# A change to a kernel

A Trainium2 kernel in raw Bass. Each change is traced through the code before it is run; then its result is given, and at the end why.

## The inputs

From the reference program:

~~~python
D_MODEL = 2048
BATCH = 1
SEQ = 256
DEPTH = 2
DEC_BATCH = 8
DEC_SEQ = 8
PAST_LEN = 256
PAGE_SIZE = 128
N_A_LAYERS = DEPTH // 2
N_B_LAYERS = DEPTH - N_A_LAYERS
POOL_WINDOWS = (2, 4, 8, 16)
N_POOL_GROUPS = len(POOL_WINDOWS)
POOL_GROUP_DIM = D_MODEL // N_POOL_GROUPS
POOL_BUF = max(POOL_WINDOWS) - 1
HEAD_DIM = 128
N_HEADS = D_MODEL // HEAD_DIM
N_KV_HEADS = 4
GQA_GROUP = N_HEADS // N_KV_HEADS
N_BRANCH = 3
CMP_BLOCK = 32
CMP_STRIDE = 16
CMP_HIDDEN = HEAD_DIM
SLC_BLOCK = 64
N_SELECT = 16
WINDOW = 512
WIN_QBLOCK = 128
SEL_QBLOCK = 16
N_BUCKETS = 32
MAX_DISTANCE = 128
D_FF = -(-8 * D_MODEL // (3 * 256)) * 256
RMS_EPS = 1e-6
SEL_BIG = 1e3
NEG_INF = -1e30
kernel_name = 'yoco_pool_nsa_decoder_step'
_drawn_inputs = setup_inputs
def setup_inputs(seed: int = 0) -> dict:
    key = jax.random.key(seed)
    ks = jax.random.split(key, 24)
    f32 = jnp.float32
    n_pages = PAST_LEN // PAGE_SIZE
    n_phys = -(-5 * DEC_BATCH * n_pages // 4)
    win_buf = min(WINDOW, PAST_LEN)
    qcols = N_HEADS * HEAD_DIM + N_BRANCH * N_HEADS
    kvcols = N_BRANCH * 2 * N_KV_HEADS * HEAD_DIM
    def nrm(k, shape, scale=1.0):
        return scale * jax.random.normal(k, shape, f32)
    perm = jax.random.permutation(ks[6], n_phys)
    page_table = perm[:DEC_BATCH * n_pages].reshape(DEC_BATCH, n_pages).astype(jnp.int32)
    return {
        'x_prompt': nrm(ks[0], (BATCH, SEQ, D_MODEL)),
        'x_sample': nrm(ks[1], (DEC_BATCH, DEC_SEQ, D_MODEL)),
        'state_pool': nrm(ks[2], (N_A_LAYERS, DEC_BATCH, POOL_BUF, D_MODEL)),
        'cache_cmp_kv': nrm(ks[3], (n_phys, PAGE_SIZE, 2, N_KV_HEADS, HEAD_DIM)),
        'cache_slc_kv': nrm(ks[4], (n_phys, PAGE_SIZE, 2, N_KV_HEADS, HEAD_DIM)),
        'state_win_kv': nrm(ks[5], (DEC_BATCH, win_buf, 2, N_KV_HEADS, HEAD_DIM)),
        'page_table': page_table,
        'norms': 1.0 + nrm(ks[7], (DEPTH, 4, D_MODEL), 0.05),
        'w_pool': nrm(ks[8], (N_A_LAYERS, N_POOL_GROUPS, POOL_GROUP_DIM, POOL_GROUP_DIM), POOL_GROUP_DIM ** -0.5),
        'pool_scale': 1.0 + nrm(ks[9], (N_A_LAYERS, D_MODEL), 0.1),
        'kv_norm': 1.0 + nrm(ks[10], (D_MODEL,), 0.05),
        'w_kv': nrm(ks[11], (D_MODEL, kvcols), D_MODEL ** -0.5),
        'cmp_pos': nrm(ks[12], (2, CMP_BLOCK, HEAD_DIM), 0.1),
        'cmp_w1': nrm(ks[13], (2, CMP_BLOCK, HEAD_DIM, CMP_HIDDEN), (CMP_BLOCK * HEAD_DIM) ** -0.5),
        'cmp_b1': nrm(ks[14], (2, CMP_HIDDEN), 0.01),
        'cmp_w2': nrm(ks[15], (2, CMP_HIDDEN, HEAD_DIM), CMP_HIDDEN ** -0.5),
        'w_q': nrm(ks[16], (N_B_LAYERS, D_MODEL, qcols), D_MODEL ** -0.5),
        'w_o': nrm(ks[17], (N_B_LAYERS, N_HEADS * HEAD_DIM, D_MODEL), (N_HEADS * HEAD_DIM) ** -0.5),
        'rel_bias': nrm(ks[18], (N_BUCKETS, N_HEADS), 0.2),
        'w_ffn_in': nrm(ks[19], (DEPTH, D_MODEL, 2 * D_FF), D_MODEL ** -0.5),
        'w_ffn_out': nrm(ks[20], (DEPTH, D_FF, D_MODEL), D_FF ** -0.5),
    }
def setup_inputs(seed=0):
    import zlib
    import numpy as np
    out = dict(_drawn_inputs(seed))
    spreads = {}
    factors = {'cmp_b1': 8.0}
    for name, (base, spread) in spreads.items():
        noise = np.random.default_rng([zlib.crc32(name.encode()), seed]).standard_normal(out[name].shape)
        drawn = base * np.exp(spread * noise) if base else spread * noise
        out[name] = __import__('jax').numpy.asarray(drawn.astype(out[name].dtype))
    for name, factor in factors.items():
        out[name] = (out[name] * factor).astype(out[name].dtype)
    return out
~~~

## The kernel

This version passes the check below. Parts that the changes do not touch are left out, as marked.

~~~python
from contextlib import ExitStack
import numpy as np
import concourse.bass as bass
from concourse import mybir
F32 = mybir.dt.float32
F32R = mybir.dt.float32r
I32 = mybir.dt.int32
ALU = mybir.AluOpType
ACT = mybir.ActivationFunctionType
AX = mybir.AxisListType
P = 128
D = 2048
KT = D // P
SEQ, DB, DS = 256, 8, 8
NS = DB * DS
NT = SEQ + NS
# ... lines 17 to 23 left out
BUF = 15
EXT_P = BUF + SEQ
EXT_B = BUF + DS
EXT = EXT_P + DB * EXT_B
NG = 4
GC = KT // NG
NH, NKV, HD = 16, 4, 128
# ... lines 31 to 33 left out
CB, CS = 32, 16
NCMP = (PAST - CB) // CS + 1
NSUB = PAST // CS
NROW = (NKV - 1) * (NT // CS) + NSUB
# ... lines 38 to 40 left out
NEW = NS
PW = KT * P
PO = HQ * P
P_POOL, P_FFN0 = 0, NG
# ... lines 45 to 52 left out
C_ID, C_IM, C_HS, C_INV, C_RV = 0, 128, 192, 192 + 3 * 128, 192 + 3 * 128 + NG * NT
# ... lines 54 to 57 left out
def plan_sbuf(nc):
    lo = (nc.sbuf_base + 31) // 32 * 32
# ... lines 60 to 65 left out
    def at(name, where, shape, dt=F32, off=None):
        n = int(np.prod(shape[1:])) * 4
        start = used.get(where, 0) if off is None else off
        used[where] = start + (n + 31) // 32 * 32
        return nc.alloc_sbuf_tensor_at(name, list(shape), dt, offset=region[where] + start)
    at.used = used
# ... lines 72 to 76 left out
def rep(ap, n):
    return ap.unsqueeze(1).broadcast_to([ap.shape[0], n, ap.shape[1]])
def spread(ap, n):
    return ap.unsqueeze(2).broadcast_to([ap.shape[0], ap.shape[1], n])
def pick(ap, off, step, n, w):
    return ap[:, off:off + n * step].rearrange("p (n s) -> p n s", n=n)[:, :, 0:w]
def build(nc, x, st, gains, consts, onehot, rel, w_pool, w_in0, w_in1, w_out0, w_out1, w_kv, w_q, w_o, flips,
          cmp_data, cmp_w1, cmp_pos, cmp_b1, cmp_w2, slc_k, slc_kv, win_k, win_kv, pages,
          y_out, pool_p_out, pool_s_out, kv_out, win_out):
    at = plan_sbuf(nc)
    h = at("h", "H", [P, KT, NT])
    y = at("y", "Y", [P, KT, NT])
    qT = at("qT", "Y", [P, KT, NT], off=0)
    hid_hi = at("hid_hi", "HID", [P, HQ, NT], F32R)
    hid_lo = at("hid_lo", "HID", [P, HQ, NT], F32R)
    ext = at("ext", "HID", [P, KT, EXT], off=0)
    kvT = at("kvT", "HID", [P, N_KVT, NT], off=0)
    stP = at("stP", "HID", [P, KT, BUF], off=KT * EXT * 4)
    bias_s = at("bias_s", "HID", [P, PAST + DS], off=N_KVT * NT * 4)
    bias_n = at("bias_n", "HID", [P, 2 * DB - 1, DS])
    x_hi = at("x_hi", "X", [P, KT, NT], F32R)
    x_lo = at("x_lo", "X", [P, KT, NT], F32R)
    w_raw = at("w_raw", "RAW", [P, 2, PW])
    w_lo = at("w_lo", "LO", [P, 2, PW], F32R)
    w_hi = at("w_hi", "HI", [P, 2, PW], F32R)
    NP_ALL = DB * NPG
# ... lines 103 to 113 stand in the diff
    w1Kp = at("w1Kp", "RAW", [P, CB, P], off=0)
    w1Vp = at("w1Vp", "Z", [P, CB, P], off=0)
    crow = at("crow", "X", [NROW, 2, 2 * P], off=KT * NT * 4)
    vP = at("vP", "RAW", [P, 2, 2, NKV * HD], off=0)
    w_rawY = at("w_rawY", "Y", [P, PW], off=0)
    pastV = at("pastV", "LO", [P, 2, 2, NKV * HD], off=0)
    pastK = at("pastK", "LO", [P, 2, NKV, PAST])
    biasP = at("biasP", "HI", [P, NH, SEQ], off=0)
    SW = 832
    sc = at("sc", "Z", [P, 3, SW], off=0)
    pT = at("pT", "Z", [P, 2, 1024])
    biasSC = at("biasSC", "Z", [P, NC4], off=CB * P * 4 + 2080)
    cst = at("cst", "S", [P, C_INV])
    few = at("few", "S", [P, 8])
    rv, epsc, epsr, b1, b1e = few[:, 0:1], few[:, 1:2], few[:, 2:3], few[:, 3:5], few[:, 5:7]
    ones = at("ones", "S", [P, P])
    gn = at("gn", "S", [P, 10, KT])
    vN = at("vN", "S", [P, NKV * HD])
    norm_at = at.used["S"] - 4 * NKV * HD
    acc = at("acc", "S", [P, NT], off=norm_at)
    r = at("r", "S", [P, NT])
    root = acc
    sq = at("sq", "S", [P, 2, NT])
# ... lines 137 to 142 left out
    pos = at("pos", "S", [P, 2, CB])
# ... lines 144 to 164 left out
    bias_dram = nc.dram_tensor("bias_rows", (NH, P, NL), F32, kind="Internal").ap()
    ps = nc.alloc_psum_tensor("ps", [P, 8, 512], F32)
# ... lines 167 to 171 left out
    sem = nc.alloc_semaphore
    x_in, const_in, st_in = [sem("x_in%d" % n) for n in range(4)], sem("const_in"), sem("st_in")
    cmp_half = sem("cmp_half")
    inv_in, w1K_in, sqx_made, x_sum = sem("inv_in"), [sem("w1K_in0"), sem("w1K_in1")], sem("sqx_made"), sem("x_sum")
    gain_in, pos_in = sem("gain_in"), sem("pos_in")
    pages_in, cmpK_in = sem("pages_in"), [sem("cmpK_in0"), sem("cmpK_in1")]
    w1V_in, cmpV_in = sem("w1V_in"), [sem("cmpV_in0"), sem("cmpV_in1")]
    raw_in = [sem("raw_in0"), sem("raw_in1")]
    w1Vp_in, w1Kp_in, oh_in, trow_out = sem("w1Vp_in"), sem("w1Kp_in"), sem("oh_in"), sem("trow_out")
    row_out = sem("row_out")
    bias_in, bias_s_in = sem("bias_in"), sem("bias_s_in")
    pastK_in, pastV_in = sem("pastK_in"), sem("pastV_in")
    states_out, rows_out, win_stored, y_stored = sem("states_out"), sem("rows_out"), sem("win_stored"), sem("y_stored")
    hi_made, lo_made, tile_made = sem("hi_made"), sem("lo_made"), sem("tile_made")
    bank_read = [sem("bank_read0"), sem("bank_read1")]
    hid_hi_made, hid_made, y_zero = sem("hid_hi_made"), sem("hid_made"), sem("y_zero")
    set_made, acc_made = sem("set_made"), sem("acc_made")
    sq_made, stat_made, root_made, r_made = (sem(n) for n in ("sq_made", "stat_made",
                                                                       "root_made", "r_made"))
    yn_made, h_made, hacc_made, hg_made = sem("yn_made"), sem("h_made"), sem("hacc_made"), sem("hg_made")
    y_pool, y_dve = sem("y_pool"), sem("y_dve")
    xhi_made, x_made, x_used = sem("xhi_made"), sem("x_made"), sem("x_used")
    silu_made, sgr_made = sem("silu_made"), sem("sgr_made")
    st_set, ext_made, ext_saved = sem("st_set"), sem("ext_made"), sem("ext_saved")
    mix_made, mixhi_made, mix_ready = sem("mix_made"), sem("mixhi_made"), sem("mix_ready")
# ... lines 197 to 203 stand in the diff
    g_sum, sig_made, gates_made = sem("g_sum"), sem("sig_made"), sem("gates_made")
    s_made, s_read, max_made, exp_made, rec_made, p_made = (sem(n) for n in ("s_made", "s_read", "max_made",
                                                                             "exp_made", "rec_made", "p_made"))
    t_made, pTa_made, pTb_made, o_made, ohi_made, o_read = (sem(n) for n in ("t_made", "pTa_made", "pTb_made",
                                                                             "o_made", "ohi_made", "o_read"))
    oN_sum, oN_made = sem("oN_sum"), sem("oN_made")
    qS_made = sem("qS_made")
    dve_chain, pool_chain = sem("dve_chain"), sem("pool_chain")
# ... lines 212 to 217 left out
    def by_tokens(t, g):
        t = t[:, g * GC:(g + 1) * GC, :] if t.shape[1] == KT else t
        return t[:, :, 0:SEQ], t[:, :, SEQ:NT].rearrange("p c (b j) -> p c b j", b=DB)
    def by_positions(t, g):
        t = t[:, g * GC:(g + 1) * GC, :] if t.shape[1] == KT else t
        return t[:, :, BUF:EXT_P], t[:, :, EXT_P:EXT].rearrange("p c (b j) -> p c b j", b=DB)[:, :, :, BUF:EXT_B]
# ... lines 224 to 232 left out
    ext_s = ext[:, :, EXT_P:EXT].rearrange("p c (b j) -> p c b j", b=DB)
# ... lines 234 to 239 left out
    def _(sp):
        def panel(c, half, src, width):
# ... lines 242 to 244 left out
            sp.dma_start(w_raw[:, slot, 0:width], src).then_inc(raw_in[slot], 16)
# ... lines 246 to 251 left out
        def across(c, src, s):
            slot = (c + s) % 2
            sp.wait_ge(lo_made, c + s - 1)
            sp.dma_start(w_raw[:, slot, :].rearrange("p (n w) -> p n w", n=GC),
                         src[0:GC, :, s * GC * P:(s + 1) * GC * P].rearrange("n p w -> p n w")).then_inc(raw_in[slot], 16)
# ... lines 257 to 268 left out
                with sp.Fori(0, HQ) as i:
                    for j in range(2):
                        panel(c + j, q * (PER_Q // 2) + i, w_in[q * (2 * HQ) + i * 2 + j], PW)
                outs(q * (PER_Q // 2), q * KT)
        def page(p):
            return sp.value_load(pgs[0:1, p:p + 1], min_val=0, max_val=cmp_data.shape[1] - 1)
# ... lines 275 to 288 stand in the diff
            sp.dma_start(rowsK[1][:, p, :, :], cmp_data[0, page(half + p)]).then_inc(cmpK_in[1], 16)
        sp.wait_ge(stat_made, 1)
        sp.dma_start(w_rawX[:, :], w_pool[0]).then_inc(raw_in[0], 16)
        sp.dma_start(cst[:, :], consts[:, 0:C_INV]).then_inc(const_in, 16)
        sp.dma_start(rv[:, :], consts[:, C_RV:C_RV + 1], allow_slow_non_contiguous=True).then_inc(const_in, 16)
        sp.dma_start(b1[:, :], cmp_b1[:, :]).then_inc(const_in, 16)
# ... lines 295 to 301 left out
        sp.wait_ge(mix_made, NG)
        sp.dma_start(w1V[:, :, :], cmp_w1[1]).then_inc(w1V_in, 16)
        sp.wait_ge(mix_ready, NG)
        sp.wait_ge(states_out, 32)
        for p in range(NP_ALL):
            if p == half:
                across(P_FFN0, w_in0, 0)
                across(P_FFN0, w_in0, 1)
# ... lines 310 to 319 left out
        sp.wait_ge(bank_read[(P_Q - 1) % 2], (P_Q - 1 + TOFF) // 2 + 1)
        sp.wait_ge(bank_read[P_Q % 2], (P_Q - 2 + TOFF) // 2 + 1)
# ... lines 322 to 324 left out
        def bias_half(n):
            h0 = n * (NH // 2)
            sp.dma_start(biasP[:, bias_at(h0):bias_at(h0) + NH // 2, :],
                         bass.AP(t, h0 * P * NL + PAST + DS - 1 - P, [[NL - 1, P], [P * NL, NH // 2], [1, SEQ]])).then_inc(bias_in, 16)
# ... lines 329 to 373 left out
    def _(act):
        A = nc.scalar.activation
        def hi_split(c, half, width=PW, src=None):
            slot = c % 2
            src = w_raw[:, slot, 0:width] if src is None else src
            act.wait_ge(raw_in[slot], half * 16 + 16 * (c // 2 + 1))
            if not isinstance(half, int) or c + 2 * half >= 2:
                act.wait_ge(tile_made, tiles_before(c - 1, half))
            nc.scalar.copy(w_hi[:, slot, 0:width], src).then_inc(hi_made, 1)
        def tile_wait(c, half):
            act.wait_ge(tile_made, half * 2 + (c + TOFF + 1))
        def squares(m, src, ready, after=lambda i: None):
            for i in range(KT):
                ready(i)
                if i >= 2:
                    act.wait_ge(acc_made, KT * (m // 2) + i)
                nc.scalar.square(sq[:, i % 2, :], src[:, i, :]).then_inc(sq_made, 1)
                after(i)
# ... lines 392 to 398 left out
        def squares_pre(a, lo, hi):
            for i in range(lo, hi):
                if i >= 4:
                    act.wait_ge(hacc_made, (KT - 2) * a + i - 3)
                dst = sq[:, i % 2, :] if i >= 2 else (acc, r)[i][:, :]
                nc.scalar.square(dst, h[:, i, :]).then_inc(sq_made, 1)
        def gelu(n, c, dst):
            act.wait_ge(cmp_pre, n + 1)
            act.wait_ge(b1_made, c + 1)
            A(dst.rearrange("p (a s) -> p a s", s=NCMP), sub0[:, 0:dst.shape[1] // NCMP, 0:NCMP],
              ACT.Gelu_apprx_tanh, bias=b1e[:, c:c + 1]).then_inc(cmp_hid, 1)
        def ffn(c, m, next_width, free=lambda: None, after=lambda: None):
            def gate(half, i):
                act.wait_ge(bank_read[c % 2], half + ((c + TOFF) // 2 + 1))
                A(sg[:, :], sg[:, :], ACT.Silu).then_inc(silu_made, 1)
            def up(half, i):
                act.wait_ge(bank_read[(c + 1) % 2], half + ((c + 1 + TOFF) // 2 + 1))
                nc.scalar.copy(hid_hi[:, i, :], hb[:, :]).then_inc(hid_hi_made, 1)
# ... lines 417 to 453 left out
            def next_split(i):
                if i < KT - 2:
                    hi_split(o + i + 2, 0, PO)
                elif next_width and i == KT - 2:
                    hi_split(o + i + 2, 0, next_width)
            sqrt_table()
            squares(m, y, lambda i: act.wait_ge(bank_read[(o + i) % 2], (o + i + TOFF) // 2 + 1), next_split)
        def post_and_pre(a, m, k, g, c):
            rms_root(m)
            hi_split(c + 1, 0)
            for i in range(KT):
                act.wait_ge(h_made, KT * a + i + 1)
                x_high(k, g, i)
                A(y[:, i, :], h[:, i, :], ACT.Copy, scale=gn[:, g, i:i + 1]).then_inc(hg_made, 1)
                if i == 9:
                    hi_split(c + 2, 0)
                if i == 13:
                    hi_split(c + 3, 0)
            squares_pre(a, 0, 8)
            hi_split(c + 4, 0)
# ... lines 474 to 491 stand in the diff
            act.wait_ge(mix_made, g + 1)
            for dst, src in zip(by_tokens(x_hi, g), by_positions(ext, g)):
                last = nc.scalar.copy(dst, src)
            last.then_inc(mixhi_made, 1)
# ... lines 496 to 526 stand in the diff
        ffn(P_FFN0, 3, PW, after=lambda: gelu(1, 1, hcS[:, 1, :]))
        post_and_pre(1, 3, 1, G_KV, P_KV)
        hi_split(P_KV + 6, 0)
        hi_split(P_KV + 7, 0)
        with act.Fori(3, N_KVT // 2 - 1) as i:
            for j in range(2):
                hi_split(P_KV + 2 + j, i)
        hi_split(P_Q, 0)
# ... lines 535 to 540 left out
        hi_split(P_Q + 1, 0)
        with act.Fori(0, NH // 2 - 1) as i:
            for j in range(2):
                hi_split(P_Q + 2 + j, i)
        hi_split(P_Q + NH, 0)
        act.wait_ge(bank_read[(P_Q + NH) % 2], (P_Q + NH + TOFF) // 2 + 1)
        A(gT[:, :], gT[:, :], ACT.Sigmoid).then_inc(sig_made, 1)
        def copy_vP(n):
            act.wait_ge(vt_sum, n + 1)
            nc.scalar.copy(vP[:, n // 2, n % 2, :], ps[:, 4 + n, :]).then_inc(vt_made, 1)
# ... lines 551 to 557 left out
        nc.scalar.copy(vCP[0:NCMP, :], ps[0:NCMP, 4, :]).then_inc(vcp_made, 1)
        def exps(p):
# ... lines 560 to 563 left out
            for n, (lo, w) in enumerate(SPANS_S if is_sample(p) else SPANS_P):
                last = A(sc[:, s3, lo:lo + w], sc[:, s3, lo:lo + w], ACT.Exp, bias=neg[:, s3, n:n + 1],
                         accum_out=tot[:, s3, n:n + 1])
            last.then_inc(exp_made, 1)
        def copy_p(p):
# ... lines 569 to 571 left out
            nc.scalar.copy(pT[:, p % 2, 0:512], ps[:, 4, :]).then_inc(pTa_made, 1)
        def out_high(p):
            u, bank = unit(p), 6 + p % 2
            if u < NH:
                act.wait_ge(o_made, p + 1)
                nc.scalar.copy(x_hi[:, u, 0:SEQ], ps[:, bank, 0:SEQ]).then_inc(ohi_made, 1)
            else:
                o = SEQ + (u - NH) * DS
                act.wait_ge(oN_sum, u - NH + 1)
                nc.scalar.copy(x_hi[:, :, o:o + DS], ps[:, bank, P:2 * P].rearrange("p (h i) -> p h i", h=NH)).then_inc(ohi_made, 1)
        def page(p):
            return act.value_load(pgs[0:1, p:p + 1], min_val=0, max_val=slc_kv.shape[0] - 1)
        def out_rows(p):
            act.wait_ge(o_made, p + 1)
            nc.scalar.copy(oN[:, :], ps[:, 6 + p % 2, 0:P]).then_inc(oN_made, 1)
# ... lines 587 to 617 left out
    def _(dve):
        V = nc.vector
        chain = [0]
        def link(ins):
            chain[0] += 1
            ins.then_inc(dve_chain, 1)
            dve.wait_ge(dve_chain, chain[0])
        def lo_split(c, half, width=PW, src=None):
            slot = c % 2
            src = w_raw[:, slot, 0:width] if src is None else src
            dve.wait_ge(hi_made, half * 2 + (c + 1))
            V.tensor_tensor(w_lo[:, slot, 0:width], src,
                            w_hi[:, slot, 0:width].bitcast(F32), ALU.subtract).then_inc(lo_made, 1)
        def tile_wait(c, half):
            dve.wait_ge(tile_made, half * 2 + (c + TOFF + 1))
        def rms_recip(m, dst=r[:, :]):
            dve.wait_ge(root_made, m + 1)
            V.reciprocal(dst, root[:, :]).then_inc(r_made, 1)
            dve.wait_ge(r_made, m + 1)
        def x_low(k, g, i):
            dve.wait_ge(xhi_made, 16 * k + i + 1)
            V.scalar_tensor_tensor(out=x_lo[:, i, :], in0=h[:, i, :], scalar=gn[:, g, i:i + 1],
                                   in1=x_hi[:, i, :].bitcast(F32), op0=ALU.mult, op1=ALU.subtract).then_inc(x_made, 1)
        def post_norm(a, m, g, c):
# ... lines 642 to 644 left out
            def add(i):
                dve.wait_ge(yn_made, 16 * a + i + 1)
                V.tensor_tensor(h[:, i, :], h[:, i, :], t_add(i), ALU.add).then_inc(h_made, 1)
# ... lines 648 to 654 left out
            for i in range(KT):
                if i > lag:
                    dve.wait_ge(h_made, KT * a + i - lag)
                V.scalar_tensor_tensor(out=t_add(i), in0=y[:, i, :], scalar=gn[:, g, i:i + 1],
                                       in1=r_post(c), op0=ALU.mult, op1=ALU.mult).then_inc(yn_made, 1)
# ... lines 660 to 663 left out
            for i in range(2, KT):
                if i == 8:
                    lo_split(c + 4, 0)
                dve.wait_ge(sq_made, 16 * m + i + 1)
# ... lines 668 to 670 left out
                V.tensor_tensor(total, total, sq[:, i % 2, :], ALU.add).then_inc(hacc_made, 1)
            lo_split(c + 5, 0)
            rms_recip(m + 1)
        def last_norm(a, m, g):
# ... lines 675 to 677 left out
            def add(i):
                dve.wait_ge(yn_made, 16 * a + i + 1)
                j = mine.index(i) % 2
                V.tensor_tensor(h[:, i, :], h[:, i, :], t_add[j], ALU.add).then_inc(y_dve, 1)
            for i in range(KT):
                j = mine.index(i) % 2 if i in mine else 0
                dst = t_add[j] if i in mine else y[:, i, :]
                if i in mine and mine.index(i) >= 2:
                    dve.wait_ge(y_dve, mine.index(i) - 1)
                V.scalar_tensor_tensor(out=dst, in0=y[:, i, :], scalar=gn[:, g, i:i + 1], in1=r_post(0),
                                       op0=ALU.mult, op1=ALU.mult).then_inc(yn_made, 1)
                if i - 1 in mine:
                    add(i - 1)
# ... lines 691 to 728 stand in the diff
                (sp_, ss_), (dp_, ds_) = blocks(src), blocks(dst)
# ... lines 730 to 742 stand in the diff
            dve.wait_ge(cmp_sum, n + 1)
            if n:
                dve.wait_ge(cmp_hid, n)
            if pages_apart:
                for dst, b_ in ((sub0, bank), (sub1, bank + 1)):
                    for p in range(NPG):
                        d_ = dst[:, :, :].rearrange("p (b h) s -> p b h s", h=NKV)[:, :, :, p * 8:p * 8 + 8]
                        s_ = ps[:, b_, :].rearrange("p (b g h s) -> p b g h s", b=DB, g=NPG, h=NKV)[:, :, p, :, :]
                        last = V.tensor_copy(d_, s_)
            else:
                V.tensor_copy(sub0[:, 0:nseq, :], pick(ps[:, bank, :], 0, NT // CS, NKV, NSUB))
                last = V.tensor_copy(sub1p[:, 0:nseq, :], pick(ps[:, bank, :], P, NT // CS, NKV, NSUB))
            link(last)
# ... lines 756 to 786 stand in the diff
        post_norm(0, 1, 1, P_FFN0)
        def ffn(c, next_width, after=lambda: None):
            def pair(q19, i, w, banks=(c % 2, (c + 1) % 2), first=True, second=True):
                half = q19 + i
                n = pairs_before(c, q19, i)
                tile_wait(c, half)
                V.tensor_tensor(sg[:, :], ps[:, banks[0], 0:NT], r[:, :], ALU.mult).then_inc(bank_read[c % 2], 1)
                if first:
                    lo_split(c + 2, half, w)
                dve.wait_ge(silu_made, n)
                V.tensor_tensor(sg[:, :], sg[:, :], r[:, :], ALU.mult).then_inc(sgr_made, 1)
# ... lines 798 to 800 left out
                V.tensor_tensor(hb[:, :], sg[:, :], ps[:, banks[1], 0:NT], ALU.mult).then_inc(bank_read[(c + 1) % 2], 1)
                if second:
                    lo_split(c + 3, half, w)
                else:
                    dve.wait_ge(bank_read[(c + 1) % 2], half + ((c + 1 + TOFF) // 2 + 1))
            def pairs_before(c_, q19, i):
                base = 1 if c_ == P_FFN0 else 1 + HT
# ... lines 808 to 810 left out
            def outs(q19, w_last, n_last=2):
                o = c + 2 * HQ
                def one(j, i, n):
                    tile_wait(o + j, q19 + i)
                    V.tensor_tensor(y[:, n, :], y[:, n, :], ps[:, (o + j) % 2, 0:NT], ALU.add).then_inc(bank_read[(o + j) % 2], 1)
# ... lines 816 to 824 left out
            dve.wait_ge(y_zero, 1 if c == P_FFN0 else 2)
# ... lines 826 to 848 left out
        def scaled(c, half, dst, bank=None):
# ... lines 850 to 925 left out
        def scores_s(p):
            b, s3, a = unit(p) - NH, p % 3, 2 * (p % 2)
            W = PAST + NEW
# ... lines 929 to 968 left out
        def out_low(p):
            u, bank = unit(p), 6 + p % 2
            dve.wait_ge(ohi_made, p + 1)
            if u < NH:
                V.tensor_tensor(x_lo[:, u, 0:SEQ], ps[:, bank, 0:SEQ], x_hi[:, u, 0:SEQ].bitcast(F32),
                                ALU.subtract).then_inc(o_read, 1)
            else:
                o = SEQ + (u - NH) * DS
                V.tensor_tensor(x_lo[:, :, o:o + DS], ps[:, bank, P:2 * P].rearrange("p (h i) -> p h i", h=NH),
                                x_hi[:, :, o:o + DS].bitcast(F32), ALU.subtract).then_inc(o_read, 1)
# ... lines 979 to 993 left out
        for i in range(KT):
            dve.wait_ge(tile_made, P_WO + TOFF + i + 1)
            V.tensor_copy(y[:, i, :], ps[:, (P_WO + i) % 2, 0:NT]).then_inc(bank_read[(P_WO + i) % 2], 1)
# ... lines 997 to 1002 left out
    def _(pool):
        G = nc.gpsimd
        def add_squares(m):
            pool.wait_ge(r_made, m)
            G.memset(acc[:, :], 0.0).then_inc(acc_made, 1)
            for i in range(KT - 1):
                pool.wait_ge(sq_made, 16 * (m - 1) + i + 1)
                pool.wait_ge(acc_made, KT * (m // 2) + i + 1)
                G.tensor_tensor(acc[:, :], acc[:, :], sq[:, i % 2, :], ALU.add).then_inc(acc_made, 1)
        def x_lows(a, k):
            for i in range(KT):
                pool.wait_ge(hg_made, KT * a + i + 1)
                pool.wait_ge(xhi_made, KT * k + i + 1)
                G.tensor_tensor(x_lo[:, i, :], y[:, i, :], x_hi[:, i, :].bitcast(F32), ALU.subtract).then_inc(x_made, 1)
        def clear_y(a, k):
            pool.wait_ge(x_made, KT * (k + 1))
            G.memset(y[:, :, :], 0.0).then_inc(y_zero, 1)
        def ffn(m):
            base = a_pairs[0]
            def pair(i, before):
                pool.wait_ge(hid_hi_made, i + before + 1)
                G.tensor_tensor(hid_lo[:, i, :], hb[:, :], hid_hi[:, i, :].bitcast(F32),
                                ALU.subtract).then_inc(hid_made, 1)
# ... lines 1026 to 1029 left out
                pool.dma_start(win_out[b], win_kv[b, DS:PAST].rearrange("t c n -> t (c n)")).then_inc(win_stored, 16)
            a_pairs[0] += HT
            if m == 3:
                pool.wait_ge(cmp_pre, 2)
                pool.dma_start(oh[:, :], onehot[:, :]).then_inc(oh_in, 16)
            add_squares(m)
        a_pairs = [0]
# ... lines 1037 to 1052 stand in the diff
        ffn(3)
        x_lows(1, 1)
        pool.wait_ge(trow_made, 1)
        pool.dma_start(row_dram[:, :], trow[:, 0:NL]).then_inc(row_out, 16)
        pool.wait_ge(row_out, 16)
        for n in range(NH // 2):
            pool.wait_ge(tile_made, P_KV + TOFF + 8 + 2 * n)
            pool.dma_start(bias_dram[2 * n:2 * n + 2, :, :], rep(row_dram[2 * n:2 * n + 2, :], P)).then_inc(trow_out, 16)
        pool.wait_ge(tile_made, P_WO + TOFF)
        G.memset(bias_n[:, :, :], NEG)
        G.memset(vCP[:, :], 0.0)
        pool.wait_ge(crow_sum, 1)
        pool.wait_ge(trow_out, 16 * (NH // 2))
        G.memset(biasSC[:, :], NEG)
        G.memset(pT[:, :, 768:1024], 0.0)
        G.memset(biasC[:, :, :, :], NEG).then_inc(mask_set, 1)
        pool.wait_ge(bank_read[(P_WO - 1) % 2], (P_WO - 1 + TOFF) // 2 + 1)
        for b in range(DB):
            last = G.tensor_copy(qS[:, b, :, :], qT[:, :, SEQ + b * DS:SEQ + (b + 1) * DS])
        last.then_inc(qS_made, 1)
        for p in range(UNITS):
# ... lines 1074 to 1076 left out
            if not is_sample(p):
# ... lines 1078 to 1082 left out
                G.tensor_tensor(v, v, spread(f[:, 4:6], SEQ), ALU.mult).then_inc(p_made, 1)
            else:
                W = PAST + NEW
# ... lines 1086 to 1088 left out
                G.tensor_tensor(v, v, spread(f[:, 1:3], W), ALU.mult).then_inc(p_made, 1)
# ... lines 1090 to 1094 left out
        for i in BY_POOL:
            pool.wait_ge(yn_made, 16 * 3 + i + 1)
            G.tensor_tensor(h[:, i, :], h[:, i, :], y[:, i, :], ALU.add).then_inc(y_pool, 1)
    @block.tensor
    def _(pe):
        M = nc.tensor.matmul
        T = nc.tensor.transpose
        def tile(c, half, kt, xh, xl, ready=None, used=None):
# ... lines 1103 to 1105 left out
            else:
                pe.wait_ge(lo_made, half * 2 + (c + 1))
                pe.wait_ge(bank_read[slot], half + (c + TOFF) // 2)
            out = ps[:, slot, 0:NT]
            for k in range(kt):
# ... lines 1111 to 1115 left out
                last = M(out, wl, xh[:, k, :], start=False, stop=(k == kt - 1))
                if used and k < kt - 1:
                    last.then_inc(used, 1)
            last.then_inc(tile_made, 1)
# ... lines 1120 to 1122 left out
        def group(c, k):
            out = [ps[:, b, 0:NT] for b in group_banks(c)]
            for s in range(GC):
                slot = (c + s) % 2
                pe.wait_ge(lo_made, c + s + 1)
                for kk in range(GC):
# ... lines 1129 to 1137 left out
                    for n in range(GC):
                        last = M(out[n], at_tile(w_hi, n), x_lo[:, i, :], start=False, stop=(i == KT - 1))
                last.then_inc(tile_made, 1)
        def after_group(c, m):
# ... lines 1142 to 1145 left out
            pe.wait_ge(bank_read[c % 2], (c + 4 + TOFF) // 2 - 1)
            tile(c + 5, None, KT, x_hi, x_lo)
        def acc_sum(m):
            pe.wait_ge(acc_made, KT * (m // 2 + 1))
            M(ps[:, STAT, 0:NT], ones[:, :], acc[:, :], start=True, stop=False)
            pe.wait_ge(sq_made, KT * m)
            M(ps[:, STAT, 0:NT], ones[:, :], sq[:, (KT - 1) % 2, :], start=False, stop=True).then_inc(stat_made, 1)
        def pre_sum(m):
            pe.wait_ge(hacc_made, (KT - 2) * (m // 2))
            M(ps[:, STAT, 0:NT], ones[:, :], acc[:, :], start=True, stop=False)
            M(ps[:, STAT, 0:NT], ones[:, :], r[:, :], start=False, stop=True).then_inc(stat_made, 1)
        def x_ready(k):
            return lambda i: pe.wait_ge(x_made, 16 * k + i + 1)
        def ffn(c, k, m, hid_before):
# ... lines 1160 to 1170 left out
            with pe.Fori(3, HQ) as i:
                for j in range(2):
                    tile(c + j, i, KT, x_hi, x_lo)
            quarter(0, hid_before + HQ)
            with pe.Fori(1, NQ) as q:
                with pe.Fori(0, HQ) as i:
                    for j in range(2):
                        tile(c + j, q * (PER_Q // 2) + i, KT, x_hi, x_lo)
                quarter(q * (PER_Q // 2), q * HQ + (hid_before + HQ))
        def compress(bank, w1, rows, half, j):
# ... lines 1181 to 1208 stand in the diff
            for n in range(GC):
                t = g * GC + n
                if t >= 2:
                    pe.wait_ge(bank_read[t % 2], t // 2)
                for k in range(GC):
                    o = (n * GC + k) * P
                    wh, wl = w_hi[:, g % 2, o:o + P], w_lo[:, g % 2, o:o + P]
                    M(ps[:, t % 2, 0:NT], wh, x_hi[:, g * GC + k, :], start=(k == 0), stop=False)
                    M(ps[:, t % 2, 0:NT], wh, x_lo[:, g * GC + k, :], start=False, stop=False)
                    last = M(ps[:, t % 2, 0:NT], wl, x_hi[:, g * GC + k, :], start=False, stop=(k == GC - 1))
# ... lines 1219 to 1225 stand in the diff
            for j in range(lo, hi):
# ... lines 1227 to 1232 stand in the diff
        values(0, 20, CB)
        values(1, 0, CB).then_inc(cmp_sum, 1)
        ffn(P_FFN0, 0, 2, 0)
        acc_sum(3)
        stay_warm(18)
        group(P_KV, 1)
        after_group(P_KV, 4)
# ... lines 1240 to 1243 left out
        with pe.Fori(3, N_KVT // 2 - 1) as i:
            for j in range(2):
                tile(P_KV + j, i, KT, x_hi, x_lo)
        tile(P_Q - 2, 0, KT, x_hi, x_lo)
        tile(P_Q - 1, 0, KT, x_hi, x_lo, used=x_used)
        tile(P_Q, 0, KT, x_hi, x_lo, x_ready(2))
        tile(P_Q + 1, 0, KT, x_hi, x_lo)
        with pe.Fori(1, NH // 2) as i:
            for j in range(2):
                tile(P_Q + j, i, KT, x_hi, x_lo)
        tile(P_Q + NH, 0, KT, x_hi, x_lo)
        def crow_part(c, w1, lo, hi):
            halves = w1[:, :, :].rearrange("p (a j) f -> p a j f", a=2)
            for j in range(lo, hi):
                rows = kvT[:, c * NKV:(c + 1) * NKV, :].rearrange("p h t -> p (h t)")[:, j:j + NROW * CS - CS + 1:CS]
                last = M(ps[0:NROW, 2 + c, 0:2 * P], rows, halves[:, :, j, :], start=(j == 0), stop=(j == CS - 1))
            return last
        def turn_sums(n, c):
            pe.wait_ge(crow_made, n + 1)
            for half in range(2):
                last = T(ps[:, 2 + c, half * P:half * P + NROW], crow[:, c, half * P:(half + 1) * P],
                         ident[0:NROW, 0:NROW])
            last.then_inc(cmp_sum, 1)
        def turn_values(n):
            br, t = n // 2, n % 2
            for v in range(NKV):
                src = kvT[:, (br + 1) * 2 * NKV + NKV + v, t * P:(t + 1) * P]
                last = T(ps[:, 4 + n, v * HD:(v + 1) * HD], src, ident)
            last.then_inc(vt_sum, 1)
        pe.wait_ge(w1Vp_in, 16)
        crow_part(1, w1Vp, 0, CS).then_inc(crow_sum, 1)
# ... lines 1275 to 1280 left out
        for br in range(NBR):
            last = M(ps[:, 7, br * NS:(br + 1) * NS], cst[0:3 * NH, C_HS + br * P:C_HS + (br + 1) * P],
                     gT[0:3 * NH, SEQ:NT], start=True, stop=True)
        last.then_inc(g_sum, 1)
        crow_part(0, w1Kp, 6, CS).then_inc(crow_sum, 1)
# ... lines 1286 to 1294 left out
        def compressed_values():
            pe.wait_ge(vt_made, 1)
            for v in range(NKV):
                last = M(ps[0:NCMP, 4, v * HD:(v + 1) * HD], hcP[:, 1, v * NCMP:(v + 1) * NCMP], w2[:, 1, :],
                         start=True, stop=True)
            last.then_inc(kc_sum, 1)
        def new_values():
            pe.wait_ge(vt_made, 2)
            for br in range(2):
                for v in range(NKV):
                    src = kvT[:, (br + 1) * 2 * NKV + NKV + v, SEQ:NT]
                    last = M(ps[br * NS:(br + 1) * NS, 5, v * HD:(v + 1) * HD], src, ident, start=True, stop=True)
# ... lines 1307 to 1340 left out
        def transposes(p):
# ... lines 1342 to 1354 left out
            W = PAST + NEW
            for br in range(2):
                for t in range(2):
                    n = br * 2 + t
                    lo = 64 + br * (W + NEW) + t * P
# ... lines 1360 to 1362 left out
        def outputs(p):
            u, bank = unit(p), 6 + p % 2
# ... lines 1365 to 1429 left out
def shape_constants():
    c = np.zeros((P, C_N), np.float32)
    c[:, C_ID:C_ID + P] = np.eye(P)
    row, col = np.arange(P)[:, None], np.arange(NS)[None, :]
# ... lines 1434 to 1448 left out
def kernel(**inputs):
# ... lines 1450 to 1466 left out
    gains = np.concatenate([norms, a["pool_scale"].reshape(1, D), a["kv_norm"].reshape(1, D)])
# ... lines 1468 to 1508 left out
~~~

## The check

Each version is built for the chip and then run in the instruction-level simulator with its race detector on. The run must end, and the outputs must be finite and agree with the reference within bounds. A version can fail by a data race, a semaphore race, a deadlock, NaN or inf, wrong values, a read of memory that it has not written, or a refusal by the build. The simulator fills memory that was never written with NaN and refuses most reads of bytes that still belong to an earlier tile.

## Change 1, to the kernel above

~~~diff
--- before.py
+++ after.py
@@ -103,11 +103,14 @@
     rowsK = (at("rowsK0", "LO", [P, NP_ALL // 2, CS, 32], off=0), at("rowsK1", "RAW", [P, NP_ALL // 2, CS, 32], off=0))
     w1K = at("w1K", "Y", [P, CB, P], off=0)
     sq_all = at("sq_all", "X", [P, 4, GC * NT], off=0)
+    hg_front = at("hg_front", "HI", [P, 3 * GC, NT], off=0)
+    hg_back = at("hg_back", "X", [P, GC, NT], off=(KT + GC) * NT * 4)
     w_rawX = at("w_rawX", "X", [P, PW], off=KT // 2 * NT * 4)
     rowsV = at("rowsV", "HID", [P, NP_ALL, CS, 32], off=0)
     stS = at("stS", "X", [P, KT, DB, BUF], off=2 * KT * NT * 4 - KT * DB * BUF * 4)
     w1V = at("w1V", "Z", [P, CB, P], off=0)
     sub1 = at("sub1", "Z", [P, DB * NKV, NSUB])
+    brow = at("brow", "Z", [P, P])
     winA = at("winA", "Z", [P, GC, EXT], off=0)
     winB = at("winB", "Z", [P, GC, EXT])
     inv = at("inv", "Z", [P, NG, CS])
@@ -197,7 +200,8 @@
     cmp_sum, cmp_pre, cmp_hid, kc_sum, kc_made = (sem(n) for n in ("cmp_sum", "cmp_pre", "cmp_hid", "kc_sum",
                                                                    "kc_made"))
     crow_sum, crow_made = sem("crow_sum"), sem("crow_made")
-    b1_sum, b1_made = sem("b1_sum"), sem("b1_made")
+    brow_sum, brow_made, b1_sum, b1_made = sem("brow_sum"), sem("brow_made"), sem("b1_sum"), sem("b1_made")
+    hgx_made = sem("hgx_made")
     tab_made, trow_sum, trow_made, mask_set, bias_made = (
         sem(n) for n in ("tab_made", "trow_sum", "trow_made", "mask_set", "bias_made"))
     vt_sum, vt_made, vcp_made = sem("vt_sum"), sem("vt_made"), sem("vcp_made")
@@ -275,14 +279,14 @@
         sp.dma_start(pgs[:, :], pages[:, :]).then_inc(pages_in, 16)
         for i in range(4):
             sp.dma_start(h[:, i * GC:(i + 1) * GC, :], x[:, i * GC:(i + 1) * GC, :]).then_inc(x_in[i], 16)
-        sp.dma_start(gn[:, :, :], gains[:, :, :]).then_inc(gain_in, 16)
         sp.dma_start(pos[:, :, :], cmp_pos[:, :, :]).then_inc(pos_in, 16)
         sp.dma_start(w1K[:, 0:CS, :], cmp_w1[0, :, 0:CS, :]).then_inc(w1K_in[0], 16)
         sp.wait_ge(pages_in, 16)
         half = NP_ALL // 2
         for p in range(half):
+            if p == half // 2:
+                sp.dma_start(stS[:, :, :, :], st[:, :, :, :]).then_inc(st_in, 16)
             sp.dma_start(rowsK[0][:, p, :, :], cmp_data[0, page(p)]).then_inc(cmpK_in[0], 16)
-        sp.dma_start(stS[:, :, :, :], st[:, :, :, :]).then_inc(st_in, 16)
         sp.dma_start(w1K[:, CS:CB, :], cmp_w1[0, :, CS:CB, :]).then_inc(w1K_in[1], 16)
         sp.dma_start(inv[:, :, :], consts[:, C_INV:C_RV].rearrange("p (g t) -> p g t", g=NG)[:, :, 0:CS]).then_inc(inv_in, 16)
         for p in range(half):
@@ -474,18 +478,28 @@
             squares_pre(a, 8, KT)
             hi_split(c + 5, 0)
             rms_root(m + 1)
+        act.dma_start(gn[:, :, :], gains[:, :, :]).then_inc(gain_in, 16)
         act.wait_ge(set_made, 1)
         sqrt_table()
-        for q in (0, 2):
+        def hg(i):
+            return hg_front[:, i, :] if i < 3 * GC else hg_back[:, i - 3 * GC, :]
+        def gained(lo, hi):
+            for i in range(lo, hi):
+                A(hg(i), h[:, i, :], ACT.Copy, scale=gn[:, 0, i:i + 1]).then_inc(hgx_made, 1)
+        def histories(lo, hi):
+            nc.scalar.copy(ext_s[:, lo:hi, :, 0:BUF], stS[:, lo:hi, :, :]).then_inc(st_set, 1)
+        for q in range(4):
             act.wait_ge(x_in[q], 16)
             nc.scalar.square(sq_all[:, q, :], h[:, q * GC:(q + 1) * GC, :].rearrange("p c t -> p (c t)")).then_inc(sqx_made, 1)
+        act.wait_ge(gain_in, 16)
+        gained(0, 2 * GC)
         rms_root(0)
+        gained(2 * GC, 3 * GC)
         act.wait_ge(st_in, 16)
-        nc.scalar.copy(ext_s[:, :, :, 0:BUF], stS[:, :, :, :]).then_inc(st_set, 1)
-        act.wait_ge(st_set, 1)
+        histories(0, GC)
         def save_states(g):
             c = slice(g * GC, (g + 1) * GC)
-            act.wait_ge(ext_made, g + 1)
+            act.wait_ge(ext_made, (1, 2, 4, 3)[g])
             nc.scalar.copy(stP[:, c, :], ext[:, c, SEQ:EXT_P])
             nc.scalar.copy(stS[:, c, :, :], ext_s[:, c, :, DS:EXT_B]).then_inc(ext_saved, 1)
         def mix_high(g):
@@ -496,31 +510,41 @@
         def pool_tile(n):
             act.wait_ge(tile_made, n + 1)
             A(y[:, n, :], ps[:, n % 2, 0:NT], ACT.Copy, scale=gn[:, G_POOL, n:n + 1]).then_inc(bank_read[n % 2], 1)
+        def square_y(i):
+            act.wait_ge(bank_read[i % 2], i // 2 + 1)
+            if i >= 2:
+                act.wait_ge(acc_made, i)
+            nc.scalar.square(sq[:, i % 2, :], y[:, i, :]).then_inc(sq_made, 1)
+        act.wait_ge(st_set, 1)
         save_states(0)
+        gained(3 * GC, KT)
+        histories(GC, KT)
         mix_high(0)
+        act.wait_ge(st_set, 2)
         save_states(1)
         hi_split(0, 0, src=w_rawX[:, :])
         mix_high(1)
+        save_states(3)
         save_states(2)
         hi_split(1, 0, src=w_rawX[:, :])
+        pool_tile(0)
         act.wait_ge(lo_made, 2)
         mix_high(2)
-        pool_tile(0)
-        pool_tile(1)
-        save_states(3)
-        pool_tile(2)
-        pool_tile(3)
+        for n in range(1, GC):
+            pool_tile(n)
         hi_split(2, 0)
-        for n in range(GC, 2 * GC - 1):
-            pool_tile(n)
+        for n in range(GC):
+            pool_tile(GC + n)
+            square_y(n)
+        hi_split(3, 0)
+        pool_tile(2 * GC)
         mix_high(3)
-        pool_tile(2 * GC - 1)
-        hi_split(3, 0)
-        def pool_ready(i):
-            if i == 12:
-                hi_split(P_FFN0, 0)
-            act.wait_ge(bank_read[i % 2], i // 2 + 1)
-        squares(1, y, pool_ready)
+        for n in range(1, GC):
+            pool_tile(2 * GC + n)
+            square_y(GC + n - 1)
+        for i in range(2 * GC - 1, KT):
+            square_y(i)
+        hi_split(P_FFN0, 0)
         gelu(0, 0, hcS[:, 0, :])
         sqrt_table()
         post_and_pre(0, 1, 0, 2, P_FFN0)
@@ -691,38 +715,41 @@
             if KT - 1 in mine:
                 add(KT - 1)
         V.memset(tab[NBUCK:NBUCK + 1, :], NEG).then_inc(tab_made, 1)
-        dve.wait_ge(gain_in, 16)
-        for q in (1, 3):
-            dve.wait_ge(x_in[q], 16)
-            hq = h[:, q * GC:(q + 1) * GC, :].rearrange("p c t -> p (c t)")
-            link(V.tensor_tensor(sq_all[:, q, :], hq, hq, ALU.mult))
-            dve.wait_ge(sqx_made, q // 2 + 1)
-            link(V.tensor_tensor(sq_all[:, q - 1, :], sq_all[:, q - 1, :], sq_all[:, q, :], ALU.add))
-        link(V.tensor_tensor(sq_all[:, 1, :], sq_all[:, 0, :], sq_all[:, 2, :], ALU.add))
+        dve.wait_ge(sqx_made, 2)
+        link(V.tensor_tensor(sq_all[:, 0, :], sq_all[:, 0, :], sq_all[:, 1, :], ALU.add))
+        dve.wait_ge(sqx_made, 3)
+        link(V.tensor_tensor(sq_all[:, 0, :], sq_all[:, 0, :], sq_all[:, 2, :], ALU.add))
+        dve.wait_ge(sqx_made, 4)
+        link(V.tensor_tensor(sq_all[:, 1, :], sq_all[:, 0, :], sq_all[:, 3, :], ALU.add))
         link(V.tensor_tensor(sq_all[:, 3, 0:2 * NT], sq_all[:, 1, 0:2 * NT], sq_all[:, 1, 2 * NT:4 * NT], ALU.add))
         V.tensor_tensor(acc[:, :], sq_all[:, 3, 0:NT], sq_all[:, 3, NT:2 * NT], ALU.add).then_inc(x_sum, 1)
         rms_recip(0)
         def inputs(g):
-            for i in range(g * GC, (g + 1) * GC):
-                V.scalar_tensor_tensor(out=ext[:, i, BUF:EXT_P], in0=h[:, i, 0:SEQ], scalar=gn[:, 0, i:i + 1],
-                                       in1=r[:, 0:SEQ], op0=ALU.mult, op1=ALU.mult)
-                last = V.scalar_tensor_tensor(out=ext_s[:, i, :, BUF:EXT_B],
-                                              in0=h[:, i, SEQ:NT].rearrange("p (b j) -> p b j", b=DB),
-                                              scalar=gn[:, 0, i:i + 1],
-                                              in1=r[:, SEQ:NT].rearrange("p (b j) -> p b j", b=DB),
-                                              op0=ALU.mult, op1=ALU.mult)
-            last.then_inc(ext_made, 1)
-            dve.wait_ge(ext_made, g + 1)
+            c = slice(g * GC, (g + 1) * GC)
+            src = hg_back if g == 3 else hg_front[:, c, :]
+            dve.wait_ge(hgx_made, (g + 1) * GC)
+            V.tensor_tensor(ext[:, c, BUF:EXT_P], src[:, :, 0:SEQ], rep(r[:, 0:SEQ], GC), ALU.mult)
+            rs = rep(r[:, SEQ:NT], GC).rearrange("p c (b j) -> p c b j", b=DB)
+            V.tensor_tensor(ext_s[:, c, :, BUF:EXT_B], src[:, :, SEQ:NT].rearrange("p c (b j) -> p c b j", b=DB), rs,
+                            ALU.mult).then_inc(ext_made, 1)
+            dve.wait_ge(ext_made, (1, 2, 4, 3)[g])
+        def mix_low(g):
+            if g == 2:
+                dve.wait_ge(states_out, 32)
+            dve.wait_ge(mixhi_made, g + 1)
+            for dst, high, src in zip(by_tokens(x_lo, g), by_tokens(x_hi, g), by_positions(ext, g)):
+                last = V.tensor_tensor(dst, src, high.bitcast(F32), ALU.subtract)
+            last.then_inc(mix_ready, 1)
         def blocks(t):
             return t[:, :, 0:EXT_P], t[:, :, EXT_P:EXT].rearrange("p c (b j) -> p c b j", b=DB)
-        def window_sums(g):
+        def window_sums(g, between=lambda n: None):
             w = 2 ** (g + 1)
             src, bufs = ext[:, g * GC:(g + 1) * GC, :], (winA, winB)
             if g == 0:
-                dve.wait_ge(st_set, 1)
                 dve.wait_ge(inv_in, 16)
             else:
                 dve.wait_ge(mix_made, g)
+            dve.wait_ge(st_set, 2 if g else 1)
             for n in range(g + 1):
                 d, dst = 2 ** n, bufs[n % 2]
                 lo = BUF - (w - 2 * d)
@@ -730,13 +757,14 @@
                 V.tensor_tensor(dp_[:, :, lo:EXT_P], sp_[:, :, lo:EXT_P], sp_[:, :, lo - d:EXT_P - d], ALU.add)
                 link(V.tensor_tensor(ds_[:, :, :, lo:EXT_B], ss_[:, :, :, lo:EXT_B], ss_[:, :, :, lo - d:EXT_B - d], ALU.add))
                 src = dst
+                between(n)
             (total, total_s), (x_, x_s) = by_positions(src, g), by_positions(ext, g)
             first = total[:, :, 0:w - 1]
             V.scalar_tensor_tensor(out=first, in0=first, scalar=float(w), in1=rep(inv[:, g, 0:w - 1], GC),
                                    op0=ALU.mult, op1=ALU.mult)
             full = rep(inv[:, g, CS - 1:CS].broadcast_to([P, DB * DS]), GC).rearrange("p c (b j) -> p c b j", b=DB)
             link(V.tensor_tensor(total_s, total_s, full, ALU.mult))
-            dve.wait_ge(ext_saved, g + 1)
+            dve.wait_ge(ext_saved, (1, 2, 4, 4)[g])
             V.scalar_tensor_tensor(out=x_, in0=total, scalar=1.0 / w, in1=x_, op0=ALU.mult, op1=ALU.subtract)
             V.tensor_tensor(x_s, total_s, x_s, ALU.subtract).then_inc(mix_made, 1)
         def cmp_join(n, bank, nseq, pages_apart):
@@ -756,31 +784,46 @@
             s1 = sub1 if pages_apart else sub1p
             V.tensor_tensor(sub0[:, 0:nseq, 0:NCMP], sub0[:, 0:nseq, 0:NCMP], s1[:, 0:nseq, 1:NSUB],
                             ALU.add).then_inc(cmp_pre, 1)
+        def bias_rows(c, bank):
+            dve.wait_ge(brow_sum, c + 1)
+            V.tensor_copy(brow[:, :], ps[:, bank, 0:P]).then_inc(brow_made, 1)
+        def between(n):
+            if n == 1:
+                mix_low(2)
+            if n == 2:
+                lo_split(2, 0)
         inputs(0)
         window_sums(0)
         inputs(1)
         window_sums(1)
+        inputs(3)
+        mix_low(0)
+        inputs(2)
         dve.wait_ge(cmp_half, 1)
         lo_split(0, 0, src=w_rawX[:, :])
-        inputs(2)
         window_sums(2)
+        mix_low(1)
+        bias_rows(0, 4)
         lo_split(1, 0, src=w_rawX[:, :])
-        inputs(3)
-        window_sums(3)
-        lo_split(2, 0)
-        for n in range(2 * GC, KT):
+        window_sums(3, between)
+        lo_split(3, 0)
+        mix_low(3)
+        for n in range(3 * GC, KT):
             dve.wait_ge(tile_made, n + 1)
             V.tensor_scalar(y[:, n, :], ps[:, n % 2, 0:NT], gn[:, G_POOL, n:n + 1], None,
                             ALU.mult).then_inc(bank_read[n % 2], 1)
-            if n % GC == 0:
-                lo_split(n // GC + 1, 0)
         def hidden_bias(c, col):
             dve.wait_ge(b1_sum, c + 1)
-            V.tensor_tensor(b1e[:, c:c + 1], b1[:, c:c + 1], col, ALU.add).then_inc(b1_made, 1)
+            V.scalar_tensor_tensor(out=b1e[:, c:c + 1], in0=col, scalar=1.0 / 32, in1=b1[:, c:c + 1], op0=ALU.mult,
+                                   op1=ALU.add).then_inc(b1_made, 1)
         dve.wait_ge(const_in, 16 * 5)
-        hidden_bias(0, ps[:, 4, 0:1])
+        hidden_bias(0, ps[:, 4, P:P + 1])
         cmp_join(0, 2, DB * NKV, True)
-        hidden_bias(1, ps[:, 0, 0:1])
+        dve.wait_ge(brow_made, 1)
+        dve.wait_ge(b1_sum, 1)
+        bias_rows(1, 0)
+        lo_split(P_FFN0, 0)
+        hidden_bias(1, ps[:, 0, P:P + 1])
         dve.wait_ge(b1_made, 2)
         dve.wait_ge(kc_sum, 1)
         V.tensor_copy(kcS[:, :], ps[:, 2, 0:DB * NKV * NCMP]).then_inc(kc_made, 1)
@@ -1037,16 +1080,9 @@
         G.memset(epsc[:, :], EPS).then_inc(hid_made, 1)
         G.memset(ones[:, :], 1.0)
         G.memset(ext[:, :, 0:BUF], 0.0).then_inc(set_made, 1)
-        for g in range(NG):
-            if g == 2:
-                pool.wait_ge(ext_saved, NG)
-                pool.dma_start(pool_p_out[:, :, :], stP[:, :, :]).then_inc(states_out, 16)
-                pool.dma_start(pool_s_out[:, :, :, :], stS[:, :, :, :]).then_inc(states_out, 16)
-                pool.wait_ge(states_out, 32)
-            pool.wait_ge(mixhi_made, g + 1)
-            for dst, high, src in zip(by_tokens(x_lo, g), by_tokens(x_hi, g), by_positions(ext, g)):
-                last = G.tensor_tensor(dst, src, high.bitcast(F32), ALU.subtract)
-            last.then_inc(mix_ready, 1)
+        pool.wait_ge(ext_saved, NG)
+        pool.dma_start(pool_p_out[:, :, :], stP[:, :, :]).then_inc(states_out, 16)
+        pool.dma_start(pool_s_out[:, :, :, :], stS[:, :, :, :]).then_inc(states_out, 16)
         add_squares(1)
         x_lows(0, 0)
         clear_y(0, 0)
@@ -1181,28 +1217,33 @@
             w = NP_ALL * 16
             return M(ps[:, bank + j // CS, half * w:(half + 1) * w], w1[:, j, :], rows[:, :, j % CS, :],
                      start=(j % CS == 0), stop=(j % CS == CS - 1))
-        def pos_bias(out, c, w1, lo, hi):
-            for j in range(lo, hi):
-                last = M(out, w1[:, j, :], pos[:, c, j:j + 1], start=(j == 0), stop=(j == CB - 1))
-            return last
+        def pos_bias(bank, c, w1):
+            for j in range(CB):
+                q = slice(32 * (j % 4), 32 * (j % 4) + 32)
+                last = M(ps[q, bank, 0:P], pos[:, c, j:j + 1].broadcast_to([P, 32]), w1[:, j, :],
+                         start=(j < 4), stop=(j >= CB - 4))
+            last.then_inc(brow_sum, 1)
+        def turn_bias(bank, c):
+            pe.wait_ge(brow_made, c + 1)
+            M(ps[:, bank, P:P + 1], brow[:, :], ones[:, 0:1], start=True, stop=True).then_inc(b1_sum, 1)
         pe.wait_ge(set_made, 1)
-        pe.wait_ge(pos_in, 16)
-        pe.wait_ge(w1K_in[0], 16)
-        pos_bias(ps[:, 4, 0:1], 0, w1K, 0, CS)
         pe.wait_ge(x_sum, 1)
         M(ps[:, STAT, 0:NT], ones[:, :], acc[:, :], start=True, stop=True).then_inc(stat_made, 1)
+        pe.wait_ge(w1K_in[0], 16)
         pe.wait_ge(cmpK_in[0], 16 * (NP_ALL // 2))
         for j in range(CS):
             compress(2, w1K, rowsK[0], 0, j)
         pe.wait_ge(w1K_in[1], 16)
-        pos_bias(ps[:, 4, 0:1], 0, w1K, CS, CB).then_inc(b1_sum, 1)
         for j in range(CS, CB):
             last = compress(2, w1K, rowsK[0], 0, j)
         last.then_inc(cmp_half, 1)
+        pe.wait_ge(pos_in, 16)
+        pos_bias(4, 0, w1K)
         pe.wait_ge(cmpK_in[1], 16 * (NP_ALL // 2))
         for j in range(CB):
             last = compress(2, w1K, rowsK[1], 1, j)
         last.then_inc(cmp_sum, 1)
+        turn_bias(4, 0)
         for g in range(NG):
             pe.wait_ge(lo_made, g + 1)
             pe.wait_ge(mix_ready, g + 1)
@@ -1219,7 +1260,7 @@
                 last.then_inc(tile_made, 1)
         pe.wait_ge(w1V_in, 16)
         pe.wait_ge(bank_read[0], KT // 2)
-        pos_bias(ps[:, 0, 0:1], 1, w1V, 0, CB).then_inc(b1_sum, 1)
+        pos_bias(0, 1, w1V)
         def values(half, lo, hi):
             n = NP_ALL // 2
             pe.wait_ge(cmpV_in[half], 16 * n)
@@ -1227,6 +1268,7 @@
                 last = compress(5, w1V, rowsV[:, half * n:(half + 1) * n, :, :], half, j)
             return last
         values(0, 0, 20)
+        turn_bias(0, 1)
         acc_sum(1)
         pe.wait_ge(cmp_hid, 1)
         M(ps[:, 2, 0:DB * NKV * NCMP], w2[:, 0, :], hcS[:, 0, :], start=True, stop=True).then_inc(kc_sum, 1)
~~~

### Trace

**1. The diff in order.**
- Buffers: `hg_front` (HI, 0), `hg_back` (X, 25600), `brow` (Z, after `sub1`).
- Semaphores: `brow_sum`, `brow_made`, `hgx_made`.
- SP: the `gn` load moves to the ACT queue, and the `stS` load moves earlier.
- ACT start: squares for all four quarters, `gained`, split `histories`, and `save_states` thresholds (1,2,4,3).
- ACT pool phase: new order of saves, splits, `pool_tile` 0..11 and `square_y` 0..15.
- DVE start: new sum of `sq_all`, and `inputs` reads `hg`. `mix_low` comes from Pool, `window_sums` gains `between`, and `ext_saved` thresholds are (1,2,4,4).
- DVE later: `bias_rows`, scaled `hidden_bias`, y tiles 12..15 only.
- Pool: loses the x_lo loop and its `states_out` wait.
- PE: `pos_bias` over four quadrants, `turn_bias`, banks 4 and 0.

**2. hg_front against w_hi.** One tile is 320*4 = 1280 bytes, so `hg_front` spans 0..15360. `w_hi` slot 0 is 0..8192 (tiles 0 to part of 6), slot 1 is 8192..16384 (tiles 6 to 11). Does `hi_split(0)` overwrite unread tiles? It follows `save_states(1)`, which waits `ext_made` 2, so `inputs(0)` and `inputs(1)` have read tiles 0..7. `hi_split(1)` follows `save_states(2)`, which waits 4. DVE order is inputs 0, 1, 3, 2, so count 4 covers group 2. Closed.

**3. X region.** `sq_all` is 0..20480, `w_rawX` 10240..18432, `hg_back` 25600..30720, `stS` 33280..40960. `hg_back` is x_lo tiles 4..7. Its writer is `gained(3 * GC, KT)` and its reader `inputs(3)` waits `hgx_made` 16. The first overwrite is `mix_low(1)`, after `dve.wait_ge(ext_made, (1, 2, 4, 3)[g])` with 3. `mix_low(0)` writes 20480..25600, just below it. `mix_low(2)` writes 30720..35840, which meets `stS`; `dve.wait_ge(states_out, 32)` covers both Pool DMAs completely. `mix_high(2)` meets `w_rawX`, after `lo_made` 2. Closed.

**4. First sum.** `sqx_made` 2, 3, 4 name quarters 1, 2, 3 from one FIFO engine. The result is q0+q1, then +q2, then +q3 into slot 1, with a `link` after each. All four quarters count once. DVE no longer waits `gain_in`, but ACT waits it before `gained` and DVE waits `hgx_made`, so later DVE reads of `gn` are ordered.

**5. Histories and saves.** `histories(0, GC)` gives `st_set` 1 and the rest gives 2. `save_states(0)` overwrites only `stS` chunks 0..3, while the second `histories` reads 4..15. `save_states(1)` is behind `act.wait_ge(st_set, 2)`. Window sums wait 1 for g=0 and 2 otherwise. Saves run 0, 1, 3, 2: window 2 needs `ext_saved` 4, as does 3. Counts agree. The ext zero fill by Pool reaches DVE through `set_made`, ACT and `hgx_made`.

**6. Operand shapes.** `inputs` uses [P,4,256] and [P,4,8,8], the latter with a stride-0 chunk dimension like `full` has. All operands are SBUF. `mix_low` subtracts two SBUF inputs and waits `mixhi_made`, which follows `mix_made`, so the DVE read of its own ext write is ordered. The rowsV load still comes after `mix_ready` 4 and `states_out` 32.

**7. Can the queues lock, first part?** DVE reaches window 1 and needs `ext_saved` 2. ACT has passed `mix_high(0)` on `mix_made` 1 and `save_states(1)` on `ext_made` 2, which `inputs(1)` gave. ACT at `mix_high(1)` needs `mix_made` 2, from window 1. ACT saves 3 and 2 need counts 3 and 4. DVE gives 3 in `inputs(3)`, then `mix_low(0)` needs `mixhi_made` 1, already given, then `inputs(2)` gives 4. Window 2 gets `ext_saved` 4 before ACT stops at `hi_split(1)`. DVE `lo_split(0)` needs `cmp_half` and `hi_made` 1, neither of which depends on later DVE work.

**8. turn_bias before the groups.** PE stops at `brow_made` 1. DVE gets there after window 2 and `mix_low(1)` (`mixhi_made` 2, before `hi_split(1)` on ACT). `brow_sum` 1 was issued earlier on PE. None of these needs `tile_made`. PE then starts group 0, and `pool_tile(0)` can go on. Closed.

**9. Second part.** Window 3 at n=1 needs `mixhi_made` 3: `mix_high(2)` needs `mix_made` 3 and `lo_made` 2, both earlier on DVE. At n=2, `lo_split(2)` needs `hi_made` 3, after `pool_tile(3)`. PE group 0 has `mix_ready` 1 and `lo_made` 1, and tiles 2 and 3 need tiles 0 and 1 read, which ACT does. Group 1 feeds `pool_tile` 4..7, then `hi_split(3)`. `pool_tile(8)` needs group 2 with `mix_ready` 3 and `lo_made` 3, both given inside window 3. `mix_high(3)` then needs `mix_made` 4, and window 3 no longer depends on ACT. The SP lines for panels 2 and 3 and `tiles_before` are left out and unchanged.

**10. Squares.** `square_y` covers 0..3, then 4..6, then 7..15: sixteen in order. `square_y(2)` needs `acc_made` 2, which is the memset plus square 0. Pool arrives after `ext_saved` 4, already reached. Pool tiles are 0; 1..3; 4..7; 8; 9..11 on ACT and 12..15 on DVE. `bank_read` passes from ACT to DVE in order, because PE tile 12 waits 6, the read of tile 10. ACT reads tile 12 of y only at `bank_read[0]` 7. y over `w1K` is safe, as every PE read of `w1K` precedes tile 0 and matmuls complete in order.

**11. Bias arithmetic.** For j = 0, 1, 2, 3 the output is partitions 0, 32, 64, 96 with `start`; j=4 adds to quadrant 0; j=31 ends quadrant 3. Does a start clear another group's bits? The Trainium skill's PSUM page makes the zero region bank × written quadrant, so four open groups are independent. Each row of a quadrant holds that quadrant's share of the sum over j. `brow` transposed against ones sums 32 copies of each share, giving 32 times the total, and `scalar=1.0 / 32` restores it. The stationary is [128,32], the moving [128,128] and the output [32,128], so the shapes agree. The later start in column 128 clears bits, not data.

**12. brow lifetime and banks.** Bank 4: DVE copies columns 0..127 and PE writes column 128 after `brow_made`. The second `bias_rows` waits `b1_sum` 1, so PE has read `brow`. Bank 0 is entered after `bank_read[0]` 8. Before the second `brow_made`, DVE needs only `cmp_sum` 1 and `brow_sum` 2. `lo_split(P_FFN0, 0)` then needs ACT's split, which follows `square_y(15)` and Pool adds, not `acc_sum`. The SP load for it needs `mix_ready` 4 and `lo_made` 3. `hidden_bias` reads one PSUM tensor. No cycle.

**13. Z space.** `w1V` ends at 16384, `sub1` at 18432, `brow` at 18944. `winA` resets the cursor to 7296, `winB` ends at 14592, `inv` at 14848, so they do not touch `brow`. `biasSC` at 18464 overlaps it but is set much later, after `crow_sum`. The size of region Z and other Z tensors stand in left-out lines, so whether 18944 fits cannot be settled there. No printed line shows an overflow.

**14. Weighing.** No certain fault appears. The riskiest new access is `hg_front` under `w_hi`, closed by `act.wait_ge(ext_made, (1, 2, 4, 3)[g])` before `hi_split(1)`. The remaining doubt is the unseen extent of Z around `brow`. The forecast is that the version passes.

Verdict before the run: it passes the check (chance of passing: 83 in 100).

### Result

The version passed the check. It also gave the right result on a Trainium2 chip.

## Why change 1 passed

A near version failed with a data race:

~~~text
RaceCondition: Single-core race (core 0)
READ(ext_54) without proper synchronization with prior op WRITE(ext_54) which is Activation instruction #20, but this READ is only synchronized with Activation instructions through #15.
Prior Instruction I-1366 : ACT TensorCopy wait:S[st_in]>=16 out=[dt.float32@ext_54_set+271:[[7280, 128], [455, 4], [23, 8], [1, 15]]] in=[dt.float32@stS_72_set:[[1920, 128], [1, 480]]]  update:S[st_set]++1
Current Instruction I-1369 : ACT TensorCopy out=[dt.float32@stS_72_set:[[1920, 128], [1, 480]]] in=[dt.float32@ext_54_set+279:[[7280, 128], [455, 4], [23, 8], [1, 15]]]  update:S[ext_saved]++1
~~~

From that version to this one:

~~~diff
--- before.py
+++ after.py
@@ -516,7 +516,7 @@
                 act.wait_ge(acc_made, i)
             nc.scalar.square(sq[:, i % 2, :], y[:, i, :]).then_inc(sq_made, 1)
+        act.wait_ge(st_set, 1)
         save_states(0)
         gained(3 * GC, KT)
-        act.wait_ge(st_set, 1)
         histories(GC, KT)
         mix_high(0)
~~~

The easiest place to break is `save_states(0)` directly after `histories(0, GC)`, both on ACT. The first copy writes positions 0..14 of each sample history in `ext_s`; the second reads `ext_s[:, c, :, DS:EXT_B]`, positions 8..22. They share 8..14 in four chunks. The second also overwrites the `stS` chunks that the first reads.

`act.wait_ge(ext_made, (1, 2, 4, 3)[g])` does not order the pair, since `inputs(0)` on DVE never waits for `st_set`. The line that does is `act.wait_ge(st_set, 1)` before `save_states(0)`.

The near version had that wait after `save_states(0)`. Its message names the pair: I-1366 writes `ext_54_set+271` from `stS` and increments `st_set`; I-1369 reads `ext_54_set+279`, eight positions on, and increments `ext_saved`. The read was synchronized only through Activation instruction #15, while the write was #20.

The rule comes from the message: issue order on ACT does not order a read after a write. The VectorE page of the Trainium skill agrees, with a stale ScalarE accumulator output measured without a semaphore. The near version on a chip: not run.

The later groups are covered by `act.wait_ge(st_set, 2)` before `save_states(1)`. The `hg_front` overlap with `w_hi` is closed by the `ext_made` waits in `save_states(1)` and `save_states(2)`.

The trace in hindsight. No step decided the real risk. Step 5 came nearest: it checked which `stS` chunks `save_states(0)` overwrites, but not its read of the `ext_s` positions just copied, and it did not quote the `st_set` 1 wait before it. Step 14 ranked `hg_front` riskiest instead; its closing line holds.

Step 12 is false in "DVE needs only `cmp_sum` 1 and `brow_sum` 2": the printed lines before the second `brow_made` also wait for `const_in` 80, `b1_sum` 1 and `brow_made` 1. No cycle follows from these.

Step 13 left the size of region Z open. The passing run shows that `brow` did no harm where it lies, but the region's size is still not printed. Step 9 relied on left-out panel and `tiles_before` lines; the finished run shows no hang there.

To carry over. When one ACT copy is split or moved so that a later ACT copy reads its output or overwrites its source, check that a wait that covers the first copy, or an explicit drain, stands before the second (here the wait on its own semaphore `st_set`), since a wait on another engine's count may not cover it.
